# A change to a kernel

A Trainium2 kernel in raw Bass. Each change is traced through the code before it is run; then its result is given, and at the end why.

## The inputs

From the reference program:

~~~python
D_MODEL = 1024
BATCH = 1
SEQ = 2048
DEPTH = 1
DEC_BATCH = 8
DEC_SEQ = 1
PAST_LEN = 16384
PAGE_SIZE = 128
MIX_W = D_MODEL
H_A = D_MODEL // 256
DK = 128
DV = 128
W_A = H_A * DV
QKV_DIM = 2 * H_A * DK + H_A * DV
CONV_W = 4
DN_CHUNK = 64
W_B = MIX_W - W_A
H_B = 4
DH_B = W_B // H_B
GM_CHUNK = 128
D_FF = 4 * D_MODEL
OFF_G = QKV_DIM
OFF_A = OFF_G + W_A
OFF_B = OFF_A + H_A
OFF_U = OFF_B + H_A
OFF_V = OFF_U + W_B
PROJ_DIM = OFF_V + W_B
EPS = 1e-6
kernel_name = "hymba_gdn_gmlp_decode_step"
_drawn_inputs = setup_inputs
def setup_inputs(seed: int = 0) -> dict:
    key = jax.random.key(seed)
    ks = jax.random.split(key, 20)
    f32 = jnp.float32
    def nrm(k, shape, scale):
        return jax.random.normal(k, shape, f32) * scale
    dt = jnp.exp(jax.random.uniform(ks[8], (DEPTH, H_A), f32, math.log(1e-3), math.log(1e-1)))
    return {
        'x_prompt': nrm(ks[0], (BATCH, SEQ, D_MODEL), 1.0),
        'x_sample': nrm(ks[1], (DEC_BATCH, DEC_SEQ, D_MODEL), 1.0),
        'state_delta': nrm(ks[2], (DEPTH, DEC_BATCH, H_A, DK, DV), 0.05),
        'state_conv': nrm(ks[3], (DEPTH, DEC_BATCH, CONV_W - 1, QKV_DIM), 1.0),
        'norm_mix_g': 1.0 + nrm(ks[4], (DEPTH, D_MODEL), 0.05),
        'w_in': nrm(ks[5], (DEPTH, D_MODEL, PROJ_DIM), D_MODEL ** -0.5),
        'conv_w': nrm(ks[6], (DEPTH, CONV_W, QKV_DIM), CONV_W ** -0.5),
        'A_log': jnp.log(jax.random.uniform(ks[7], (DEPTH, H_A), f32, 1.0, 16.0)),
        'dt_bias': dt + jnp.log(-jnp.expm1(-dt)),
        'o_norm_g': 1.0 + nrm(ks[9], (DEPTH, DV), 0.05),
        'v_norm_g': 1.0 + nrm(ks[10], (DEPTH, W_B), 0.05),
        'w_s': nrm(ks[11], (DEPTH, H_B, GM_CHUNK, GM_CHUNK), GM_CHUNK ** -0.5),
        'b_s': 1.0 + nrm(ks[12], (DEPTH, H_B, GM_CHUNK), 0.1),
        'w_o': nrm(ks[13], (DEPTH, MIX_W, D_MODEL), MIX_W ** -0.5),
        'norm_ffn_g': 1.0 + nrm(ks[14], (DEPTH, D_MODEL), 0.05),
        'w_up': nrm(ks[15], (DEPTH, D_MODEL, D_FF), D_MODEL ** -0.5),
        'w_down': nrm(ks[16], (DEPTH, D_FF, D_MODEL), D_FF ** -0.5),
        'norm_f_g': 1.0 + nrm(ks[17], (D_MODEL,), 0.05),
    }
def setup_inputs(seed=0):
    import zlib
    import numpy as np
    out = dict(_drawn_inputs(seed))
    spreads = {}
    factors = {'o_norm_g': 3.177}
    for name, (base, spread) in spreads.items():
        noise = np.random.default_rng([zlib.crc32(name.encode()), seed]).standard_normal(out[name].shape)
        drawn = base * np.exp(spread * noise) if base else spread * noise
        out[name] = __import__('jax').numpy.asarray(drawn.astype(out[name].dtype))
    for name, factor in factors.items():
        out[name] = (out[name] * factor).astype(out[name].dtype)
    return out
~~~

## The kernel

This version passes the check below. Parts that the changes do not touch are left out, as marked.

~~~python
from contextlib import ExitStack
import concourse.bass as bass
from concourse import mybir
F32 = mybir.dt.float32
F32R = mybir.dt.float32r
I32 = mybir.dt.int32
ALU = mybir.AluOpType
ACT = mybir.ActivationFunctionType
AX = mybir.AxisListType
P = 128
D = 1024
KT = D // P
T = 2048
NCH = T // P
NS = 8
# ... lines 16 to 18 left out
HW = H * DK
# ... lines 20 to 24 left out
FF = 4 * D
BLK = 1024
NBT = BLK // P
GH = 2
NG = FF // P // GH
# ... lines 30 to 32 left out
def heads(ap, n=H):
    return ap.rearrange("p (h d) -> p h d", h=n)
# ... lines 35 to 51 left out
def rsqrt(eng, sem, base, r, m, tmp, fused=False):
# ... lines 53 to 76 left out
        last = pe.matmul(out, wh, xh, start=False, stop=stop and k == n - 1, skip_group_check=skip)
    return last
class Stats:
    def __init__(self, c, st, tag, junk):
        self.c, self.junk = c, junk
        self.ss, self.ms, self.rt, self.rs = (st.sb(tag + n, [P, 10]) for n in ("ss", "ms", "rt", "rs"))
        self.squared, self.ms_made, self.refined = c.sem(tag + "squared"), c.sem(tag + "ms_made"), c.sem(tag + "refined")
    def square(self, act, m, col, src, r=P):
        wait(act, self.squared, m)
        act.activation(self.junk[0:r, :], src, ACT.Square, accum_out=self.ss[0:r, col:col + 1]).then_inc(self.squared, 1)
    def scales(self, eng, pair, col, n=2, r=P):
        eng.wait_ge(self.squared, pair * 2 + n)
        cols = slice(col, col + n)
        eng.tensor_scalar(self.ms[0:r, cols], self.ss[0:r, cols], 1.0 / D, EPS, ALU.mult, ALU.add).then_inc(self.ms_made, 1)
        eng.wait_ge(self.ms_made, pair + 1)
        rsqrt(eng, self.refined, pair * RSQRT_STEPS, self.rs[0:r, cols], self.ms[0:r, cols], self.rt[0:r, cols])
    def scaled(self, eng, pair, col, out, src, gain, r=P):
        eng.wait_ge(self.refined, (pair + 1) * RSQRT_STEPS)
        return eng.scalar_tensor_tensor(out=out, in0=src, scalar=self.rs[0:r, col:col + 1], in1=gain[0:r, :],
                                        op0=ALU.mult, op1=ALU.mult)
# ... lines 97 to 99 left out
        self.gain, self.xn, self.hi, self.lo, self.bank, self.two_banks = gain, xn, hi, lo, bank, two_banks
# ... lines 101 to 113 left out
    def cut_hi(self, act, m, k, cols, r=P):
# ... lines 115 to 118 left out
    def cut_lo(self, dve, m, k, cols, r=P):
# ... lines 120 to 125 left out
class Stage:
    def __init__(self, nc, stack):
        self.nc, self.stack = nc, stack
    def sb(self, name, shape, dt=F32):
        return self.stack.enter_context(self.nc.sbuf_tensor(name, shape, dt))
# ... lines 131 to 151 left out
    sb, sem = st.sb, c.sem
# ... lines 153 to 179 left out
HALF = P // 2
# ... lines 181 to 265 left out
class Keys:
    def __init__(self, c, io, room, bank, ga_exp):
        self.c, self.io, self.bank, self.ga_exp = c, io, bank, ga_exp
        tile = lambda n: room[:, n * HW:(n + 1) * HW]
        self.kt, self.em, self.nm = [tile(0), tile(1)], [tile(2), tile(3)], [tile(4), tile(5)]
        self.blk = room[:, 0:HALF * HALF].rearrange("p (i j) -> p i j", j=HALF)
# ... lines 272 to 286 left out
    def store(self, sp, n):
        sp.wait_ge(self.s["n_made"], n + 1)
        nm, stored = heads(self.nm[n % 2]), self.s[f"n_stored{n % 2}"]
# ... lines 290 to 318 left out
    def scale(self, dve, n):
        c, s, nm, bank = self.c, self.s, self.nm[n % 2], self.bank[n % 2]
# ... lines 321 to 338 left out
        for h in range(H):
            ins = dve.scalar_tensor_tensor(out=head(nm, h), in0=head(bank, h), scalar=c.negb[:, n, h:h + 1],
# ... lines 341 to 345 left out
        blk, s = self.blk, self.s
        if j == 1:
            dve.wait_ge(s["blk_loaded"], 16)
        rows, cols = HALF - 1 - j, j
# ... lines 350 to 357 left out
def project(c, io, stack):
    nc, sem, psum = c.nc, c.sem, c.psum
    st = Stage(nc, stack)
    sb = st.sb
# ... lines 362 to 372 left out
    xn = room[:, 0:2 * D].rearrange("p (a d) -> p a d", a=2)
    gain, junk = room[:, 2 * D:3 * D], room[:, 3 * D:4 * D]
# ... lines 375 to 378 left out
    xs_loaded, gain_loaded = sem("xs_loaded"), sem("gain_loaded")
# ... lines 380 to 401 left out
    with nc.Block() as block:
# ... lines 403 to 449 left out
        def split_hi(eng, t):
# ... lines 451 to 453 left out
            eng.activation(w_hi[t % 2][:, :, 0:m], w_raw[:, t % 2, :, 0:m], ACT.Copy).then_inc(whi_made, 1)
# ... lines 455 to 464 left out
        def _(eng):
# ... lines 466 to 483 left out
            for t in range(NT):
# ... lines 485 to 493 left out
                for g, cols, bank in blocks():
                    eng.wait_ge(p_ready, t * NB5 + g + 1)
                    m = min(cols.stop, T) - cols.start
                    if kind == "ab":
                        ins = eng.activation(c.ab[:, cols], bank[0:2 * H, :], ACT.Copy)
                    elif kind == "conv":
                        ins = eng.activation(line[:, 3 + cols.start:3 + cols.start + m], bank[:, 0:m], ACT.Copy)
                    else:
                        ins = eng.activation(y[:, cols.start:cols.start + m], bank[:, 0:m],
                                             ACT.Silu if kind == "gate" else ACT.Copy)
                    if g == NB5 - 1 and kind != "ab":
                        ins = eng.activation(c.p_s[:, f:f + 1, :], bank[:, m:].unsqueeze(1), ACT.Copy)
                    ins.then_inc(bank_free, 1)
# ... lines 507 to 512 left out
        def _(eng):
            def split_lo(t):
                eng.wait_ge(whi_made, t + 1)
                m = width(t)
                eng.tensor_tensor(w_lo[t % 2][:, :, 0:m], w_raw[:, t % 2, :, 0:m], w_hi[t % 2][:, :, 0:m].bitcast(F32),
                                  ALU.subtract).then_inc(wlo_made, 1)
# ... lines 519 to 525 left out
            def convolve(t, f):
# ... lines 527 to 530 left out
                for j in range(1, 4):
                    eng.wait_ge(conv, (t - 1) * 3 + j)
                    ins = eng.scalar_tensor_tensor(out=y[:], in0=line[:, j:j + T], scalar=tap(j), in1=y[:],
                                                   op0=ALU.mult, op1=ALU.add)
                    if j == 3:
                        ins.then_inc(conv_made, 1)
                    else:
                        ins.then_inc(conv, 1)
                eng.tensor_copy(c.tail[:, f:f + 1, :], line[:, T:T + 3].unsqueeze(1)).then_inc(tail_made, 1)
            eng.wait_ge(gain_loaded, 16)
# ... lines 541 to 548 left out
            eng.tensor_copy(c.taps[:], psum[7][:, 0:NCONV * 28].rearrange("p (f r) -> p f r", r=28)).then_inc(taps_made, 1)
# ... lines 550 to 597 left out
def mix_constants(c, io, ws):
    nc, sem, psum = c.nc, c.sem, c.psum
# ... lines 600 to 607 left out
        eng.affine_select(out=ws, in_=ws, compare_op=ALU.is_ge, fill=0.0, base=0,
                          pattern=[[0, H], [-1, P]], channel_multiplier=1).then_inc(masked, 1)
# ... lines 610 to 614 left out
    def dve(eng):
        eng.wait_ge(turned, 1)
        eng.tensor_copy(c.wsT[:], psum[3][:, :]).then_inc(copied, 1)
# ... lines 618 to 620 left out
def mix(c, io, stack):
    nc, sem, psum = c.nc, c.sem, c.psum
    st = Stage(nc, stack)
    sb = st.sb
# ... lines 625 to 633 left out
    junk, junk_q, vt, gt, gb, dif, emQ, eg = (sb(n, [P, HW]) for n in ("junk", "junk_q", "vt", "gt", "gb", "dif", "emQ", "eg"))
# ... lines 635 to 643 left out
    S, ga = c.S, c.ga
# ... lines 645 to 663 left out
    def by_head(pe, bank, lhsT, rhs, opens=True, closes=True, group=False):
# ... lines 665 to 669 left out
        hi, lo, bank, cols = oT_hi[o % 2], oT_lo[o % 2], (bG, bH)[half], slice(half * 512, (half + 1) * 512)
# ... lines 671 to 677 left out
        last = three_pass(pe, bank, [(hi[:, k, :], lo[:, k, :], c.wo_hi[:, k, cols], c.wo_lo[:, k, cols])
                                     for k in (range(H, KT) if part == 0 else range(H))], start=part == 0, stop=part == 1)
        if part == 1:
            last.then_inc(s["wo_ready"], 1)
    def pe_pass(pe, n):
# ... lines 683 to 739 left out
        if F:
# ... lines 741 to 746 left out
            last.then_inc(s["y_ready"], 1)
    def x1_add(dve, o, half):
        cols = slice(half * 512, (half + 1) * 512)
# ... lines 750 to 752 left out
        dve.tensor_tensor(x1[o % 2][:, cols], (bG, bH)[half], xres[o % 2][:, cols], ALU.add).then_inc(s["x1_made"], 1)
    def build_u(dve, f):
# ... lines 755 to 757 left out
        for b in range(2):
# ... lines 759 to 762 left out
            ins = dve.transpose(u[up:up + q32, :, low:low + q32], t[low:low + q32, :, 0:q32])
        ins.then_inc(s["u_turned"], 1)
    def dve_pass(dve, n):
# ... lines 766 to 769 left out
        if L:
            dve.wait_ge(s["p_ready"], q + 1)
            dve.wait_ge(s["av_made"], q + 1)
            for h in range(H):
                ins = dve.scalar_tensor_tensor(out=head(R, h), in0=head(bO, h), scalar=c.negg[:, q, h:h + 1],
                                               in1=head(av, h), op0=ALU.mult, op1=ALU.add)
            ins.then_inc(s["r_made"], 1)
        if O:
            dve.wait_ge(s["oTa_hi"], o + 1)
            dve.tensor_tensor(oT_lo[o % 2][:, 0:H, :], heads(bX), oT_hi[o % 2][:, 0:H, :].bitcast(F32),
                              ALU.subtract).then_inc(s["oTa_lo"], 1)
        if L:
            dve.wait_ge(s["gm_ready"], q + 1)
            wait(dve, s["oTb_lo"], q)
            dve.tensor_tensor(ob[:], bF, c.b_row[:], ALU.add).then_inc(s["ob_sum"], 1)
# ... lines 785 to 793 left out
        if L:
            dve.wait_ge(s["oTb_hi"], q + 1)
            dve.tensor_tensor(oT_lo[q % 2][:, H:KT, :], heads(ob[:]), oT_hi[q % 2][:, H:KT, :].bitcast(F32),
                              ALU.subtract).then_inc(s["oTb_lo"], 1)
            dve.wait_ge(s["sd_ready"], q + 1)
            for h in range(H):
                ins = dve.scalar_tensor_tensor(out=head(S, h), in0=head(S, h), scalar=ga[:, q, 5, h:h + 1], in1=head(bX, h),
                                               op0=ALU.mult, op1=ALU.add)
            ins.then_inc(s["s_updated"], 1)
            dve.wait_ge(s["o_squared"], q + 1)
            dve.wait_ge(s["epsq_made"], q + 1)
            dve.scalar_tensor_tensor(out=ms[:, 0:H], in0=oss[:], scalar=1.0 / DK, in1=epsq[q % 2][:],
                                     op0=ALU.mult, op1=ALU.add).then_inc(s["ms_made"], 1)
        if F:
            dve.wait_ge(s["vb_squared"], f + 1)
            dve.tensor_scalar(ms[:, H:H + 1], ss8[:], 1.0 / HW, EPS, ALU.mult, ALU.add).then_inc(s["ms_made"], 1)
# ... lines 810 to 812 left out
        if L:
            wait(dve, s["oT_ready"], q)
            dve.tensor_tensor(heads(oa[:]), heads(bO), along(rs[:, 0:H]), ALU.mult).then_inc(s["oa_part"], 1)
        if F:
# ... lines 817 to 819 left out
            dve.tensor_tensor(heads(av[:]), heads(vt[:]), along(c.alpha[:, f, :]), ALU.mult).then_inc(s["av_made"], 1)
            dve.wait_ge(s["q_squared"], f + 1)
            dve.tensor_scalar(epsq[f % 2][:], ssq[:], EPS, DK * EPS, ALU.add, ALU.mult).then_inc(s["epsq_made"], 1)
        if F:
# ... lines 824 to 828 left out
            dve.wait_ge(s["y_ready"], f + 1)
            dve.tensor_copy(heads(U[0:HALF, :])[:, :, HALF:P], heads(bY[0:HALF, 0:H * HALF])).then_inc(s["u_final"], 1)
    def act_pass(act, n):
# ... lines 832 to 839 left out
        if O:
            act.wait_ge(s["oT_ready"], o + 1)
            wait(act, s["wo_ready"], 2 * (o - 1))
            act.activation(oT_hi[o % 2][:, 0:H, :], heads(bX), ACT.Copy).then_inc(s["oTa_hi"], 1)
        if F:
            act.wait_ge(s["pt_v"], f + 1)
            wait(act, s["av_made"], f)
            act.activation(vt[:], bD, ACT.Copy).then_inc(s["v_copied"], 1)
            act.wait_ge(s["pt_g"], f + 1)
            wait(act, s["gg_made"], f)
            act.activation(gt[:], bE, ACT.Copy).then_inc(s["g_copied"], 1)
        if L:
            act.wait_ge(s["w_ready"], q + 1)
            wait(act, s["sd_ready"], q)
            act.activation(w[:], bY, ACT.Copy).then_inc(s["w_made"], 1)
            act.wait_ge(s["ob_made"], q + 1)
            wait(act, s["wo_ready"], 2 * (q - 1))
            act.activation(oT_hi[q % 2][:, H:KT, :], heads(ob[:]), ACT.Copy).then_inc(s["oTb_hi"], 1)
            act.wait_ge(s["o_ready"], q + 1)
            for h in range(H):
                ins = act.activation(head(sqo, h), head(bO, h), ACT.Square, accum_out=oss[:, h:h + 1])
            ins.then_inc(s["o_squared"], 1)
        if F:
            act.wait_ge(s["pt_k"], f + 1)
            for h in range(H):
                ins = act.activation(head(kd[f % 2], h), head(bE, h), ACT.Copy, scale=ga[:, f, 4, h:h + 1])
            ins.then_inc(s["kd_made"], 1)
            act.wait_ge(s["pt_b"], f + 1)
            wait(act, s["ms_made"], 2 * f)
            act.activation(junk[:], bF, ACT.Square, accum_out=ss8[:]).then_inc(s["vb_squared"], 1)
            act.wait_ge(s["pt_q"], f + 1)
            wait(act, s["epsq_made"], f)
            for h in range(H):
                ins = act.activation(head(junk_q, h), head(bD, h), ACT.Square, accum_out=ssq[:, h:h + 1])
            ins.then_inc(s["q_squared"], 1)
            act.wait_ge(s["x_ready"], f + 1)
            act.activation(xs[:], bY[0:HALF, 0:H * HALF], ACT.Copy).then_inc(s["xs_made"], 1)
    def pool_pass(pool, n):
# ... lines 878 to 882 left out
        if F:
            pool.wait_ge(s["gb_loaded"], 16 * (f + 1))
            pool.tensor_tensor(heads(dif[:]), heads(gb[:]), along(ga[:, f, 2, :]), ALU.subtract).then_inc(s["dif_made"], 1)
# ... lines 886 to 898 left out
        if F:
            pool.wait_ge(s["g_copied"], f + 1)
            pool.tensor_tensor(heads(gg[f % 2][:]), heads(gt[:]), across(c.o_gain[:]), ALU.mult).then_inc(s["gg_made"], 1)
    def load_raw(sp, f):
        wait(sp, s["u_turned"], f - 1)
        wait(sp, s["y_ready"], f - 1)
        for b in range(2):
            sp.dma_start(heads(T64[f % 2][b * HALF:(b + 1) * HALF, :]), tv[b, f]).then_inc(s["t64_loaded"], 16)
        sp.dma_start(N21[f % 2][HALF:P, :], io["n21_dram"][f]).then_inc(s["n21_loaded"], 16)
        wait(sp, s["qk_ready"], f - 1)
        wait(sp, s["qe_made"], f - 1)
        sp.dma_start(heads(qt[f % 2][:]), raw_tile(f, 0)).then_inc(s["qt_loaded"], 16)
# ... lines 911 to 915 left out
        sp.dma_start(heads(kt[f % 2][:]), raw_tile(f, 1)).then_inc(s["kt_loaded"], 16)
        for tile, group, loaded, turned in ((vraw, 2, "v_loaded", "pt_v"), (graw, 3, "gate_loaded", "pt_g"),
                                            (braw, 5, "vb_loaded", "pt_b")):
            wait(sp, s[turned], f)
            sp.dma_start(heads(tile[:]), raw_tile(f, group)).then_inc(s[loaded], 16)
# ... lines 921 to 923 left out
    def sp_pass(sp, n):
# ... lines 925 to 934 left out
        if n < NCH:
            wait(sp, s["ob_made"], n - 1)
            sp.dma_start(heads(ut[n % 2][:]), raw_tile(n, 4)).then_inc(s["ut_loaded"], 16)
# ... lines 938 to 942 left out
    def cut_w_o_hi(act, k):
        act.wait_ge(wo_loaded[k % 2], 16 * (k // 2) + 16)
        act.activation(c.wo_hi[:, k, :], wo_raw[k % 2], ACT.Copy).then_inc(wo_hi_made, 1)
    def cut_w_o_lo(dve, k):
        dve.wait_ge(wo_hi_made, k + 1)
        dve.tensor_tensor(c.wo_lo[:, k, :], wo_raw[k % 2], c.wo_hi[:, k, :].bitcast(F32), ALU.subtract).then_inc(wo_lo_made, 1)
    with nc.Block() as block:
        @block.sync
        def _(sp):
# ... lines 952 to 958 left out
            sp.dma_start(io["new_delta_prompt"][0, 0].rearrange("h k v -> k h v"), heads(S[:])).then_inc(s["delta_stored"], 16)
# ... lines 960 to 991 left out
def sample(c, io, stack):
    nc, sem, psum = c.nc, c.sem, c.psum
    st = Stage(nc, stack)
    sb = st.sb
    N = NS
# ... lines 997 to 1004 left out
    acc, part = sb("s_acc", [P, NCONV, N]), sb("s_part", [P, NCONV, N])
# ... lines 1006 to 1009 left out
    sq = sb("s_sq", [N, 3 * HW])
# ... lines 1011 to 1022 left out
    bank = [b[0:N, :] for b in psum]
# ... lines 1024 to 1028 left out
    with nc.Block() as block:
        @block.sync
        def _(eng):
# ... lines 1032 to 1038 left out
            eng.dma_start(io["new_conv_sample"][0, :, 0:2, :], io["state_conv"][0, :, 1:3, :]).then_inc(s["stored"], 16)
            eng.wait_ge(s["rows_made"], 6)
            eng.dma_start(io["new_conv_sample"][0, :, 2, :], rows[:]).then_inc(s["stored"], 16)
            eng.dma_start(io["new_conv_prompt"][0, 0], prow[:]).then_inc(s["stored"], 16)
            eng.wait_ge(s["tok_made"], 1)
            eng.dma_start(io["new_gmlp_v_sample"][0, :, 0, :], tok[5][:]).then_inc(s["stored"], 16)
            eng.wait_ge(s["outer_added"], 8)
            eng.dma_start(io["new_delta_sample"][0].rearrange("b h k v -> k (b h) v"), states[:]).then_inc(s["stored"], 16)
            eng.wait_ge(s["stored"], 16 * 5)
        @block.tensor
        def _(pe):
# ... lines 1050 to 1054 left out
            pe.transpose(bank[6][:, 0:8], c.ab[:, T:TW], c.ident[0:8, 0:8]).then_inc(s["ab_turned"], 1)
# ... lines 1056 to 1070 left out
            pe.matmul(psum[3][:, 0:N * H], c.ones[0:N, :], egm[:].rearrange("t b h -> t (b h)"), start=True, stop=True).then_inc(s["eg_ready"], 1)
# ... lines 1072 to 1096 left out
            for half in range(2):
                cols = slice(half * 512, (half + 1) * 512)
                three_pass(pe, y_banks[half], [(oT_hi[:, k, :], oT_lo[:, k, :], c.wo_hi[:, k, cols], c.wo_lo[:, k, cols])
                                               for k in range(KT)]).then_inc(s["y_ready"], 1)
# ... lines 1101 to 1111 left out
        def _(act):
# ... lines 1113 to 1119 left out
            for i, bk in enumerate((0, 1, 5)):
                act.activation(sq[:, i * HW:(i + 1) * HW], bank[bk], ACT.Square).then_inc(s["squared"], 1)
            act.wait_ge(g_made, 1)
            own_a.did(act, act.activation(eg[:], g[:, 0, :], ACT.Exp))
            act.activation(egm[:, 0, :], eg[:], ACT.Copy).then_inc(s["rest_made"], 1)
            act.wait_ge(s["o_summed"], 1)
            act.activation(sq[:, 0:HW], o[:], ACT.Square).then_inc(s["osq"], 1)
            act.wait_ge(s["oT_ready"], 1)
            act.activation(oT_hi[:], psum[7][:, 0:KT * N].rearrange("p (k t) -> p k t", k=KT), ACT.Copy).then_inc(s["oT_hi_made"], 1)
        @block.vector
        def _(dve):
# ... lines 1131 to 1138 left out
            dve.tensor_tensor(acc[:], acc[:], part[:], ALU.add).then_inc(s["acc_made"], 1)
            dve.wait_ge(s["raw_turned"], 1)
            for i in range(3):
                dve.tensor_copy(rows[:, i * 512:(i + 1) * 512], bank[i]).then_inc(s["rows_made"], 1)
                dve.tensor_copy(prow[:, i * 512:(i + 1) * 512], psum[3 + i][0:3, :]).then_inc(s["rows_made"], 1)
# ... lines 1144 to 1150 left out
            dve.tensor_scalar(ms[:, 8:9], ss[:, 8:9], 1.0 / HW, EPS, ALU.mult, ALU.add).then_inc(s["ms_made"], 1)
# ... lines 1152 to 1166 left out
            for h in range(H):
                dve.tensor_tensor(km[:, h], kT[:, h, :].unsqueeze(1).to_broadcast([P, N, N]), c.eye8[:], ALU.mult)
                ins = dve.tensor_tensor(qm[:, h], qT[:, h, :].unsqueeze(1).to_broadcast([P, N, N]), c.eye8[:], ALU.mult)
            ins.then_inc(s["masks_made"], 1)
            dve.wait_ge(s["eg_ready"], 1)
            dve.tensor_copy(egb[:], psum[3][:, 0:N * H].rearrange("p (b h) -> p b h", h=H)).then_inc(s["egb_made"], 1)
# ... lines 1173 to 1185 left out
            dve.tensor_tensor(o[:], o[:], qk_prod[:], ALU.add).then_inc(s["o_summed"], 1)
# ... lines 1187 to 1191 left out
            dve.tensor_scalar(oms[:], oss[:], 1.0 / DK, EPS, ALU.mult, ALU.add).then_inc(s["oms_made"], 1)
# ... lines 1193 to 1196 left out
            def update(u):
# ... lines 1198 to 1201 left out
                dve.tensor_tensor(part_s, outer_banks[u % 4].rearrange("p (b v) -> p b v", b=4), part_s,
                                  ALU.add).then_inc(s["outer_added"], 1)
# ... lines 1204 to 1206 left out
            dve.tensor_tensor(oT_lo[:], psum[7][:, 0:KT * N].rearrange("p (k t) -> p k t", k=KT), oT_hi[:].bitcast(F32),
                              ALU.subtract).then_inc(s["oT_lo_made"], 1)
            for u in range(4):
                update(u)
            for half in range(2):
                cols = slice(half * 512, (half + 1) * 512)
                dve.wait_ge(s["y_ready"], half + 1)
                did(dve.tensor_tensor(c.x_s[:, cols], y_banks[half], c.x_s[:, cols], ALU.add))
            for u in range(4, 8):
                update(u)
def ffn(c, io, stack):
    nc, sem, psum = c.nc, c.sem, c.psum
    st = Stage(nc, stack)
# ... lines 1220 to 1225 stand in the diff
    h_lo = sb("h_lo", [P, KT, W], F32R)
    up_raw = sb("up_raw", [P, 2, KT, P])
    dn_raw = sb("dn_raw", [P, D])
    up_hi = [sb(f"up_hi{i}", [P, KT, P], F32R) for i in range(2)]
# ... lines 1230 to 1237 stand in the diff
    relu = sb("relu", [P, NZ * ZW])
    sqr = sb("sqr", [P, ZW])
# ... lines 1240 to 1246 stand in the diff
    out_made = [sem(f"out_made{b}") for b in range(2)]
    row_scaled = sem("row_scaled")
    stored = [sem(f"stored{i}") for i in range(2)]
# ... lines 1250 to 1255 stand in the diff
    UNITS = (2 * NBT, 2 * NBT + 2)
    def slot(blk, m):
        return acc[:, (blk * NBT + m) % ACCS, :]
    def zblocks(blk, i):
# ... lines 1260 to 1271 stand in the diff
        @block.sync
        def _(eng):
            def load_rows(blk, m):
                row = blk * BLK + m * P
                eng.dma_start(slot(blk, m), io["x1_dram"][row:row + P, :]).then_inc(acc_loaded[blk][m % 4], 16)
            def store_rows(blk, m):
                row = blk * BLK + m * P
                eng.wait_ge(out_made[blk], m + 1)
                eng.dma_start(io["y_prompt"][0, row:row + P, :], slot(blk, m)).then_inc(stored[m % 2], 16)
            def weights(tn, p, up, dn):
                if up is not None:
                    eng.wait_ge(s["up_lo_made"], tn + 1)
                    eng.dma_start(up_raw[:, p], w_up[:, :, bass.ds(up * P, P)]).then_inc(up_loaded[p], 16)
                if dn is not None:
                    eng.wait_ge(s["dn_lo_made"], tn + 1)
                    eng.dma_start(dn_raw[:], w_down[bass.ds(dn * P, P), :]).then_inc(s["dn_loaded"], 16)
            eng.dma_start(gain[:], io["norm_ffn_g"][0:1, :].to_broadcast([P, D])).then_inc(s["gain_loaded"], 16)
# ... lines 1289 to 1296 left out
            eng.dma_start(fgain[:], io["norm_f_g"].rearrange("(a d) -> a d", a=1).to_broadcast([P, D])).then_inc(s["fgain_loaded"], 16)
            for m in range(4):
                load_rows(1, m)
            for blk in range(2):
# ... lines 1301 to 1304 left out
                if blk == 0:
                    weights(NTL - 2, 0, 0, NTL - 1)
                    weights(NTL - 1, 1, 1, 0)
                    for m in range(NBT):
                        if 2 <= m < 6:
                            eng.wait_ge(stored[m % 2], 16 * (m // 2))
                            load_rows(1, m + 2)
                        elif m >= 6:
                            eng.wait_ge(stored[m % 2], 16 * (m // 2))
                        if m < 4:
                            store_rows(0, m)
                        elif m == 5:
                            store_rows(0, 4)
                            store_rows(0, 5)
                        elif m > 5:
# ... lines 1320 to 1332 stand in the diff
            for pair in range(NBT // 2):
                norms[0].scales(pool, pair, 2 * pair)
            norms[1].scales(pool, 0, 0)
            norms[1].scales(pool, 1, 2)
            pool.wait_ge(s["fgain_loaded"], 16)
            for pair in range(2):
                finals[0].scales(pool, pair, 2 * pair)
                for m in (2 * pair, 2 * pair + 1):
                    row = slot(0, m)
                    pool.tensor_tensor(row, row, finals[0].rs[:, m:m + 1].to_broadcast([P, D]), ALU.mult).then_inc(row_scaled, 1)
                    pool.wait_ge(row_scaled, m + 1)
                    pool.tensor_tensor(row, row, fgain[:], ALU.mult).then_inc(out_made[0], 1)
            norms[1].scales(pool, 2, 4)
            norms[1].scales(pool, 3, 6)
# ... lines 1347 to 1355 stand in the diff
                act.wait_ge(up_loaded[p], (t - p) * 8 + 16)
                wait(act, s["z_ready"], (t - 1) * NZ + 1)
                act.activation(up_hi[p][:], up_raw[:, p], ACT.Copy).then_inc(s["up_hi_made"], 1)
            def group(blk, gi, par, last):
                for j in range(GH):
                    t = blk * NTL + gi * GH + j
                    if not (last and blk == 1 and j == GH - 1):
                        up_hi_cut(t + 1, (j + 1) % 2)
                    act.wait_ge(s["dn_loaded"], t * 16 + 16)
                    act.wait_ge(s["y_ready"], outputs_before(blk, gi) + 1)
                    act.activation(dn_hi[:, j, :], dn_raw[:], ACT.Copy).then_inc(s["dn_hi_made"], 1)
                    for b, cols, bank in zblocks(blk, par * GH + j):
                        q = t * NZ + b
                        act.wait_ge(s["z_ready"], q + 2)
                        act.wait_ge(s["sqr_made"], q + 1)
                        rl = relu[:, cols]
                        act.activation(rl, bank, ACT.Relu).then_inc(s["relu_made"], 1)
                        act.wait_ge(s["relu_made"], q + 1 + ZB)
                        act.activation(z_hi[:, j, cols], rl, ACT.Square).then_inc(s["zhi_made"], 1)
            def square(blk, m):
# ... lines 1376 to 1385 stand in the diff
            for m in range(NBT):
                if m % 2 == 0 and m + 2 < NBT:
                    square(0, m + 2)
                    square(0, m + 3)
                cut_hi(0, m)
            with act.Fori(0, NG // 2 - 1) as ii:
                for par in range(2):
                    group(0, ii * 2 + par, par, False)
            group(0, NG - 2, 0, False)
            group(0, NG - 1, 1, True)
            act.wait_ge(s["sqr_made"], NTL * NZ + 2)
            act.wait_ge(s["zhi_made"], NTL * NZ)
            for m in range(4):
                square(1, m)
            act.wait_ge(norms[1].squared, 4)
            for m in range(NBT):
# ... lines 1402 to 1404 left out
            act.wait_ge(finals[0].squared, NBT)
            for m in (4, 5):
                square(1, m)
            cut_hi(1, 4)
            for m in (6, 7):
                square(1, m)
            norms[1].square(act, NBT, NBT, c.x_s[:], NS)
            for m in range(5, NBT):
                cut_hi(1, m)
            norms[1].cut_hi(act, NBT, 0, slice(BLK, W), NS)
            act.wait_ge(norms[1].squared, NBT + 1)
            with act.Fori(0, NG // 2 - 1) as ii:
                for par in range(2):
                    group(1, ii * 2 + par, par, False)
            group(1, NG - 2, 0, False)
# ... lines 1420 to 1429 stand in the diff
                dve.wait_ge(s["up_hi_made"], t + 1)
                dve.tensor_tensor(up_lo[p][:], up_raw[:, p], up_hi[p][:].bitcast(F32), ALU.subtract).then_inc(s["up_lo_made"], 1)
            def add(blk, gi, unit):
                u, toks, half, bank, dst = unit
                dve.wait_ge(s["y_ready"], outputs_before(blk, gi) + u + 2)
                dve.tensor_tensor(dst, bank, dst, ALU.add).then_inc(s["y_added"], 1)
            def group(blk, gi, par, last):
                for j in range(GH):
                    t = blk * NTL + gi * GH + j
                    if not (last and blk == 1 and j == GH - 1):
                        up_lo_cut(t + 1, (j + 1) % 2)
                    dve.wait_ge(s["dn_hi_made"], t + 1)
                    dve.tensor_tensor(dn_lo[:, j, :], dn_raw[:], dn_hi[:, j, :].bitcast(F32), ALU.subtract).then_inc(s["dn_lo_made"], 1)
                    for b, cols, bank in zblocks(blk, par * GH + j):
                        q = t * NZ + b
                        dve.wait_ge(s["relu_made"], q + 1 + ZB)
                        dve.wait_ge(s["zlo_made"], q + 1)
                        sq = sqr[:, 0:cols.stop - cols.start]
# ... lines 1448 to 1454 stand in the diff
            def normalise(blk, m):
                norms[blk].normalise(dve, m, m, m // 2, m, slot(blk, m))
            def finish(blk, m):
                row = slot(blk, m)
# ... lines 1459 to 1468 stand in the diff
                if m + 1 < NBT:
                    normalise(0, m + 1)
                cut_lo(0, m)
            with dve.Fori(0, NG // 2 - 1) as ii:
                for par in range(2):
                    group(0, ii * 2 + par, par, False)
            group(0, NG - 2, 0, False)
            group(0, NG - 1, 1, True)
            us = units(0)
            for m in range(NBT):
                add(0, NG - 1, us[2 * m])
                add(0, NG - 1, us[2 * m + 1])
# ... lines 1481 to 1485 left out
            for m in range(4, NBT):
                if m + 1 < NBT:
                    normalise(1, m + 1)
                else:
                    norms[1].normalise(dve, NBT, 0, NBT // 2, NBT, c.x_s[:], NS)
                cut_lo(1, m)
            norms[1].cut_lo(dve, NBT, 0, slice(BLK, W), NS)
            for m in range(4, NBT):
                finish(0, m)
            with dve.Fori(0, NG // 2 - 1) as ii:
                for par in range(2):
                    group(1, ii * 2 + par, par, False)
            group(1, NG - 2, 0, False)
            group(1, NG - 1, 1, True)
# ... lines 1500 to 1511 stand in the diff
                b, cols, bank = zb
                pe.wait_ge(s["relu_made"], t * NZ + b + 1)
                three_pass(pe, bank, [(up_hi[p][:, k, :], up_lo[p][:, k, :], h_hi[:, k, cols], h_lo[:, k, cols])
                                      for k in range(KT)]).then_inc(s["z_ready"], 1)
            def up_tile(blk, gi, par, j):
                t = blk * NTL + gi * GH + j
                pe.wait_ge(s["up_lo_made"], t + 1)
                for zb in zblocks(blk, par * GH + j):
                    up_block(t, j % 2, zb)
# ... lines 1521 to 1528 stand in the diff
                before = outputs_before(blk, gi)
                pe.wait_ge(s["zlo_made"], t * NZ + (GH - 1) * NZ + 1)
                pe.wait_ge(s["dn_lo_made"], t + GH - 1)
                pe.wait_ge(s["y_added"], before + 1)
                for unit in us[0:ZB]:
                    down(unit, range(GH - 1), True, False)
                pe.wait_ge(s["zlo_made"], t * NZ + GH * NZ + 1)
                pe.wait_ge(s["dn_lo_made"], t + GH)
                for unit in us[0:ZB]:
                    down(unit, [GH - 1], False, True).then_inc(s["y_ready"], 1)
                for unit in us[ZB:]:
                    pe.wait_ge(s["y_added"], before + unit[0] - ZB + 2)
                    down(unit, range(GH), True, True).then_inc(s["y_ready"], 1)
                    if between and unit[0] % 2:
                        between(unit[0] // 2)
            def group(blk, gi, par):
                for j in range(GH):
                    up_tile(blk, gi, par, j)
                down_group(blk, gi)
            def turn(blk, m):
                norms[blk].turn(pe, m, m % 4)
            def first_block(blk, b):
                zb = zblocks(blk, 0)
                tiles = (3, 6, NBT)[b]
                if b == 0:
# ... lines 1554 to 1559 stand in the diff
            for blk in range(2):
                if blk == 0:
                    for m in range(4):
                        turn(0, m)
                first_block(blk, 0)
                for m in range(4, NBT):
                    turn(blk, m)
                    if m == 6:
                        first_block(blk, 1)
                if blk == 1:
                    norms[1].turn(pe, NBT, 0, NS)
# ... lines 1571 to 1574 left out
                with pe.Fori(1, NG // 2 - (1 if blk == 0 else 0)) as ii:
                    for par in range(2):
                        group(blk, ii * 2 + par, par)
                if blk == 0:
# ... lines 1579 to 1581 left out
                    pe.wait_ge(s["relu_made"], NTL * NZ + ZB)
                    down_group(0, NG - 1, lambda m: turn(1, m - 2) if 2 <= m < 6 else None)
def build(nc, named):
    with ExitStack() as stack:
        c, io = Shared(), named
# ... lines 1587 to 1592 left out
        def use(st):
            mine = []
            def sem(name):
                mine.append(st.enter_context(nc.semaphore(name)))
# ... lines 1597 to 1609 left out
            zeroing.append((st, zero))
        use(stack)
        io["p_dram"] = nc.dram_tensor("p_dram", (NF * P, T), F32).ap()
        io["x1_dram"] = nc.dram_tensor("x1_dram", (T, D), F32).ap()
        io["g_dram"] = nc.dram_tensor("g_dram", (NCH * H, P), F32).ap()
        io["n_dram"] = nc.dram_tensor("n_dram", (2 * H * NCH, HALF * HALF), F32).ap()
        io["n21_dram"] = nc.dram_tensor("n21_dram", (NCH, HALF, H * HALF), F32).ap()
        io["t_dram"] = nc.dram_tensor("t_dram", (2 * H * NCH, HALF * HALF), F32).ap()
# ... lines 1618 to 1624 stand in the diff
            c.upto = keep.sb("upto", [P, P])
            c.eye8 = keep.sb("eye8", [P, NS, NS])
            c.p_s = keep.sb("p_s", [P, NF, NS])
            c.tail = keep.sb("tail", [P, NCONV, 3])
            c.taps = keep.sb("taps", [P, NCONV, 28])
            c.ab_room = keep.sb("ab", [P, TW])
            c.ab = c.ab_room[0:2 * H, :]
            c.ga = keep.sb("ga", [P, NCH, 6, H])
            c.alpha, c.negb, c.negg = (keep.sb(n, [P, NCH, H]) for n in ("alpha", "negb", "negg"))
# ... lines 1634 to 1640 left out
                c.S = k2.sb("S", [P, HW])
# ... lines 1642 to 1671 left out
    arrays, io = {}, {}
# ... lines 1673 to 1675 left out
        io[name] = nc.dram_tensor(f"in_{name}_dram", a.shape, _mybir.dt.from_np(a.dtype), kind="ExternalInput").ap()
    for name, shape in _OUTS:
        io[name] = nc.dram_tensor(f"out_{name}_dram", shape, _mybir.dt.float32, kind="ExternalOutput").ap()
# ... lines 1679 to 1681 left out
~~~

## The check

Each version is built for the chip and then run in the instruction-level simulator with its race detector on. The run must end, and the outputs must be finite and agree with the reference within bounds. A version can fail by a data race, a semaphore race, a deadlock, NaN or inf, wrong values, a read of memory that it has not written, or a refusal by the build. The simulator fills memory that was never written with NaN and refuses most reads of bytes that still belong to an earlier tile.

## Change 1, to the kernel above

~~~diff
--- before.py
+++ after.py
@@ -1220,6 +1220,7 @@
     sb = lambda name, shape, dt=F32: st.sb("f_" + name, shape, dt)
     n = NS
     W = BLK + n
+    PAD = 32
     ACCS = 12
     acc = sb("acc", [P, ACCS, D])
     h_hi = sb("h_hi", [P, KT, W], F32R)
@@ -1230,8 +1231,9 @@
     up_lo = [sb(f"up_lo{i}", [P, KT, P], F32R) for i in range(2)]
     dn_hi = sb("dn_hi", [P, GH, D], F32R)
     dn_lo = sb("dn_lo", [P, GH, D], F32R)
-    z_hi = sb("z_hi", [P, GH, W], F32R)
-    z_lo = sb("z_lo", [P, GH, W], F32R)
+    z = sb("z", [P, GH, 2 * (BLK + PAD)], F32R)
+    z_hi, z_sample, z_lo = z[:, :, 0:W], z[:, :, BLK:BLK + 2 * PAD], z[:, :, BLK + 2 * PAD:]
+    s_acc = c.x_s_room
     NZ = 3
     ZW = W // NZ
     ZB = 4
@@ -1240,7 +1242,7 @@
     xn = sb("xn", [P, 2, D])
     gain, fgain = sb("gain", [P, D]), sb("fgain", [P, D])
     names = """up_loaded0 up_loaded1 dn_loaded up_hi_made up_lo_made dn_hi_made dn_lo_made z_ready relu_made zhi_made
-        sqr_made zlo_made y_ready y_added gain_loaded fgain_loaded""".split()
+        sqr_made zlo_made y_ready y_added gain_loaded fgain_loaded z_padded s_saved s_zeroed s_placed low_moved s_summed s_final s_stored""".split()
     s = {nm: sem("f_" + nm) for nm in names}
     up_loaded = [s["up_loaded0"], s["up_loaded1"]]
     acc_loaded = [[sem(f"acc_loaded{b}_{i}") for i in range(4)] for b in range(2)]
@@ -1250,6 +1252,8 @@
     junk = relu[:, 0:D]
     norms = [Norm(c, st, f"fn{b}_", gain, junk, xn, h_hi, h_lo, lambda k, half: psum[2 + half], True) for b in range(2)]
     finals = [Stats(c, st, f"ff{b}_", junk) for b in range(2)]
+    final_s = Stats(c, st, "ffs_", xn[:, 1, :])
+    s_low = xn[0:n, 0, :]
     w_up = io["w_up"][0].rearrange("(k p) n -> p k n", p=P)
     w_down = io["w_down"][0]
     NTL = FF // P
@@ -1260,12 +1264,13 @@
         ends = (ZW, 2 * ZW, W if blk else BLK)
         return [(b, slice(b * ZW, ends[b]), psum[(i * NZ + b) % ZB][:, 0:ends[b] - b * ZW]) for b in range(NZ)]
     def units(blk):
-        out = [(u, slice((u // 2) * P, (u // 2 + 1) * P), u % 2, psum[ZB + u % ZB][:, :],
-                slot(blk, u // 2)[:, (u % 2) * 512:(u % 2 + 1) * 512]) for u in range(2 * NBT)]
-        if blk == 1:
-            out += [(u, slice(BLK, W), u % 2, psum[ZB + u % ZB][0:n, :], c.x_s[:, (u % 2) * 512:(u % 2 + 1) * 512])
-                    for u in range(2 * NBT, UNITS[1])]
+        before = 2 * blk
+        out = sample_units() if blk == 1 else []
+        out += [(u + before, slice((u // 2) * P, (u // 2 + 1) * P), u % 2, psum[ZB + (u + before) % ZB][:, :],
+                 slot(blk, u // 2)[:, (u % 2) * 512:(u % 2 + 1) * 512]) for u in range(2 * NBT)]
         return out
+    def sample_units():
+        return [(u, None, u, psum[ZB + u][0:2 * PAD, :], s_acc[:, u * 512:(u + 1) * 512]) for u in range(2)]
     def outputs_before(blk, gi):
         return (NG * UNITS[0] if blk else 0) + gi * UNITS[blk]
     with nc.Block() as block:
@@ -1320,13 +1325,13 @@
                             store_rows(0, m)
                 else:
                     weights(2 * NTL - 2, 0, None, NTL - 1)
+            eng.wait_ge(s["s_final"], 1)
+            eng.dma_start(io["y_sample"].rearrange("b s d -> (b s) d"), s_acc[0:n, :]).then_inc(s["s_stored"], 16)
             for m in range(NBT):
                 eng.wait_ge(stored[m % 2], 16 * (NBT // 2 + m // 2))
                 store_rows(1, m)
-            eng.wait_ge(out_made[1], NBT + 1)
+            eng.wait_ge(s["s_stored"], 16)
             eng.wait_ge(stored[0], 16 * NBT)
-            eng.dma_start(io["y_sample"].rearrange("b s d -> (b s) d"), c.x_s[:]).then_inc(stored[0], 16)
-            eng.wait_ge(stored[0], 16 * NBT + 16)
             eng.wait_ge(stored[1], 16 * NBT)
         @block.gpsimd
         def _(pool):
@@ -1347,9 +1352,9 @@
             norms[1].scales(pool, 4, 8, 1, NS)
             finals[0].scales(pool, 2, 4)
             finals[0].scales(pool, 3, 6)
+            final_s.scales(pool, 0, 0, 1, NS)
             for pair in range(NBT // 2):
                 finals[1].scales(pool, pair, 2 * pair)
-            finals[1].scales(pool, NBT // 2, NBT, 1, NS)
         @block.scalar
         def _(act):
             def up_hi_cut(t, p):
@@ -1376,10 +1381,14 @@
                 act.wait_ge(acc_loaded[blk][m % 4], 16 * (m // 4) + 16)
                 norms[blk].square(act, m, m, slot(blk, m))
             def finished_square(blk, m):
-                act.wait_ge(s["y_added"], outputs_before(blk, NG - 1) + 2 * m + 3)
+                act.wait_ge(s["y_added"], outputs_before(blk, NG - 1) + 2 * blk + 2 * m + 3)
                 finals[blk].square(act, m, m, slot(blk, m))
             def cut_hi(blk, m):
                 norms[blk].cut_hi(act, m, m % 4, slice(m * P, (m + 1) * P))
+            act.activation(z_sample, heads(c.ident[:], GH), ACT.Copy, scale=0.0).then_inc(s["z_padded"], 1)
+            act.activation(s_low, c.x_s[:], ACT.Copy).then_inc(s["s_saved"], 1)
+            act.wait_ge(s["s_zeroed"], 1)
+            act.activation(c.x_s[:], s_low, ACT.Copy).then_inc(s["s_placed"], 1)
             square(0, 0)
             square(0, 1)
             up_hi_cut(0, 0)
@@ -1420,10 +1429,12 @@
             group(1, NG - 1, 1, True)
             act.wait_ge(s["sqr_made"], 2 * NTL * NZ + 2)
             act.wait_ge(s["zhi_made"], 2 * NTL * NZ)
+            act.wait_ge(s["y_added"], outputs_before(1, NG - 1) + 3)
+            act.activation(s_low, s_acc[PAD:PAD + n, :], ACT.Copy).then_inc(s["low_moved"], 1)
+            act.wait_ge(s["s_summed"], 1)
+            final_s.square(act, 0, 0, s_acc[0:n, :], NS)
             for m in range(NBT):
                 finished_square(1, m)
-            act.wait_ge(s["y_added"], outputs_before(1, NG) + 1)
-            finals[1].square(act, NBT, NBT, c.x_s[:], NS)
         @block.vector
         def _(dve):
             def up_lo_cut(t, p):
@@ -1448,7 +1459,12 @@
                         dve.tensor_tensor(sq, relu[:, cols], relu[:, cols], ALU.mult).then_inc(s["sqr_made"], 1)
                         dve.wait_ge(s["zhi_made"], q + 1)
                         dve.wait_ge(s["sqr_made"], q + 3)
-                        dve.tensor_tensor(z_lo[:, j, cols], sq, z_hi[:, j, cols].bitcast(F32), ALU.subtract).then_inc(s["zlo_made"], 1)
+                        if cols.stop > BLK:
+                            ends = slice(BLK, W)
+                            dve.tensor_tensor(z_sample[:, j, PAD:PAD + n], sq[:, BLK - cols.start:], z_hi[:, j, ends].bitcast(F32), ALU.subtract)
+                        cols = slice(cols.start, min(cols.stop, BLK))
+                        dve.tensor_tensor(z_lo[:, j, cols], sq[:, 0:cols.stop - cols.start], z_hi[:, j, cols].bitcast(F32),
+                                          ALU.subtract).then_inc(s["zlo_made"], 1)
                 if not last:
                     for unit in units(blk):
                         add(blk, gi, unit)
@@ -1459,10 +1475,13 @@
                 finals[blk].scaled(dve, m // 2, m, row, row, fgain).then_inc(out_made[blk], 1)
             def cut_lo(blk, m):
                 norms[blk].cut_lo(dve, m, m % 4, slice(m * P, (m + 1) * P))
+            dve.wait_ge(s["s_saved"], 1)
+            dve.memset(s_acc[:], 0.0).then_inc(s["s_zeroed"], 1)
             dve.sem_inc(s["zlo_made"], 1)
             dve.sem_inc(s["sqr_made"], 2)
             dve.sem_inc(s["y_added"], 1)
             dve.wait_ge(s["gain_loaded"], 16)
+            dve.wait_ge(s["s_placed"], 1)
             normalise(0, 0)
             up_lo_cut(0, 0)
             for m in range(NBT):
@@ -1500,12 +1519,16 @@
             for unit in units(1):
                 add(1, NG - 1, unit)
                 u = unit[0]
-                if u % 4 == 3 and u > 4:
-                    finish(1, (u - 7) // 2)
-                    finish(1, (u - 7) // 2 + 1)
+                if u == 3:
+                    dve.wait_ge(s["low_moved"], 1)
+                    dve.tensor_tensor(s_acc[0:n, :], s_acc[0:n, :], s_low, ALU.add).then_inc(s["s_summed"], 1)
+                elif u % 4 == 1 and u > 6:
+                    if u == 9:
+                        final_s.scaled(dve, 0, 0, s_acc[0:n, :], s_acc[0:n, :], fgain, NS).then_inc(s["s_final"], 1)
+                    finish(1, (u - 9) // 2)
+                    finish(1, (u - 9) // 2 + 1)
             finish(1, NBT - 2)
             finish(1, NBT - 1)
-            finals[1].scaled(dve, NBT // 2, NBT, c.x_s[:], c.x_s[:], fgain, NS).then_inc(out_made[1], 1)
         @block.tensor
         def _(pe):
             def up_block(t, p, zb):
@@ -1521,8 +1544,23 @@
             def down(unit, js, first, last):
                 u, toks, half, bank, _ = unit
                 cols = slice(half * 512, (half + 1) * 512)
+                if toks is None:
+                    return down_sample(bank, js, cols, first, last)
                 return three_pass(pe, bank, [(z_hi[:, j, toks], z_lo[:, j, toks], dn_hi[:, j, cols], dn_lo[:, j, cols]) for j in js],
                                   start=first, stop=last)
+            def down_sample(bank, js, cols, first, last):
+                for j in js:
+                    both = lambda: pe.matmul(bank, z_sample[:, j, :], dn_hi[:, j, cols], start=first and j == 0,
+                                             stop=last and j == GH - 1, skip_group_check=True)
+                    high = lambda: pe.matmul(bank[0:PAD, :], z_sample[:, j, 0:PAD], dn_lo[:, j, cols], start=False, stop=False,
+                                             skip_group_check=True)
+                    if j == 0:
+                        both()
+                        ins = high()
+                    else:
+                        high()
+                        ins = both()
+                return ins
             def down_group(blk, gi, between=None):
                 us = units(blk)
                 t = blk * NTL + gi * GH
@@ -1554,6 +1592,7 @@
                     pe.wait_ge(s["up_lo_made"], blk * NTL + 1)
                 pe.wait_ge(norms[blk].lo_made, 2 * tiles + (2 if b == 2 and blk == 1 else 0))
                 up_block(blk * NTL, 0, zb[b])
+            pe.wait_ge(s["z_padded"], 1)
             pe.sem_inc(s["relu_made"], ZB)
             pe.sem_inc(s["z_ready"], 1)
             pe.sem_inc(s["y_ready"], 1)
@@ -1618,7 +1657,8 @@
         c.psum = [stack.enter_context(nc.psum_tensor(f"bank{i}", [P, 512], F32)) for i in range(8)]
         keep = Stage(nc, stack)
         c.ident = keep.sb("ident", [P, P])
-        c.x_s = keep.sb("x_s", [NS, D])
+        c.x_s_room = keep.sb("x_s", [HALF, D])
+        c.x_s = c.x_s_room[0:NS, :]
         with ExitStack() as mixing:
             keep = Stage(nc, mixing)
             c.ones = keep.sb("ones", [P, P])
~~~

### Trace

1. Hunks in order.
 - `PAD = 32` is added.
 - `z_hi` and `z_lo` become views of one tile `z` of [128, 2, 2112]. `z_sample` is columns 1024:1088 and `s_acc` is `c.x_s_room`.
 - Eight semaphores are added.
 - `final_s` and `s_low` are added, both living in `xn`.
 - `units(1)` puts two sample units first, on banks 4 and 5 with 64 rows.
 - SP stores `y_sample` after `s_final`, on `s_stored`.
 - Pool gets `final_s.scales`.
 - ACT gets pad, save, place, low move and sample square.
 - DVE gets memset, a split z_lo write, summing and new finish points.
 - PE gets `down_sample` and the `z_padded` wait.
 - `x_s` grows to 64 rows.

2. Views. W = 1032, so `z_hi` is 0:1032, `z_sample` 1024:1088 and `z_lo` 1088:2112, which is 1024 wide. The sample's high part is columns 1024:1032, or `z_sample[0:8]`. The low part is `PAD:PAD+n`, columns 1056:1064. Prompt tokens use `toks` up to 1024, so `z_lo` suffices. The overlap of `z_hi` and `z_sample` is the intended eight columns.

3. Space, per partition.
 - acc 49152, h 66048, up_raw 8192, dn_raw 4096, up_hi and up_lo 16384, dn 16384, z 16896.
 - relu 4128, sqr 1376, xn 8192, gains 8192, five Stats of 160 = 800.
 - ident 512, x_s 4096.
 - The sum is 204448 against about 212992 usable. Growth is 384 + 160 bytes, because more partitions of `x_s` cost nothing per partition. About 8.5 KB remains for what the left-out lines hold.
 - Eleven semaphores are added; their total cannot be formed here.

4. Are the pad columns written before PE reads them? ACT copies `heads(c.ident[:], GH)`, [128, 2, 64], with scale 0.0 into `z_sample`, the same shape. PE waits `z_padded` before `pe.sem_inc(s["relu_made"], ZB)`. ACT and DVE write z only after `relu_made >= q + 1 + ZB`, which includes that seed, so later overwrites of columns 1024:1032 and 1056:1064 are ordered after the pad. In block 0, b = 2 covers 688:1024 and leaves the pad alone.

5. DVE split, block 1, b = 2: cols 688:1032, `sq` 344 wide, `sq[:, 336:]` 8 wide, `ends` 1024:1032 and output `z_sample[:, j, 32:40]`; the shapes agree. Then cols becomes 688:1024 with `sq[:, 0:336]`. In block 0 cols stays 688:1024, 336 wide. The sample write carries no increment; the next DVE write carries `zlo_made`. The Trainium skill's VectorE page says that the queue is strict FIFO and that an op starts only after the pipe of the one before has emptied, so the increment on the later op follows the sample write. The page warns of same-engine stale reads, but the reader here is PE, behind the wait.

6. May DVE overwrite the low columns while PE still reads the last group? ACT waits `y_ready >= outputs_before(blk, gi) + 1` before `dn_hi`, which counts every unit of the earlier group and the seed. DVE waits `dn_hi_made` before its z writes, and ACT's own z writes follow in its queue.

7. `down_sample`. Units 0 and 1 lie inside `us[0:ZB]`. First call js = [0]: `both` with start True over 64 rows, then `high` on rows 0:32, start False. Second call js = [1]: `high`, then `both` with stop True, returned and given `y_ready`. By the Trainium skill's PSUM page a starting matmul clears the bits of the bank over the quadrants it writes, then sets them; the 64-row write covers quadrants 0 and 1, so `high` accumulates. Rows 0:8 hold hi·hi + hi·lo and rows 32:40 lo·hi: the three products. The waits `zlo_made >= t * NZ + 4` and `dn_lo_made >= t + 1` cover j = 0, and the second pair covers j = 1.

8. Bank reuse. Unit u uses bank 4 + u % 4 and list index equals u. For u = 4 the wait is before + 2: seed plus unit 0 added. For u = 17 it is before + 15: units 0 to 13. Across groups, 16 and 17 leave banks 4 and 5 in use, but `y_added >= before + 1` requires all earlier adds.

9. Startup on `x_s`. ACT saves rows 0:8 into `xn[0:8, 0]`; DVE waits `s_saved`, clears 64 rows and signals; ACT waits `s_zeroed`, places the rows back and increments `s_placed`; DVE waits that before `normalise(0, 0)` writes `xn`. The save-to-place read on ACT is ordered through DVE. Do block 0 adds touch `s_acc`? No: `units(0)` has no sample units. So `norms[1].square` and the sample normalise see the original rows, and block 1 adds come after `y_ready`, which depends on them. Rows 8:32 and 40:64 are cleared before the adds read them.

10. Tail, with base = `outputs_before(1, NG - 1)`. After unit u, `y_added` is base + u + 2. ACT's low move waits base + 3, that is unit 1. It copies rows 32:40 to `xn[0:8, 0]`, whose last reader was PE's sample turn before block 1's matmuls. At u = 3 DVE waits `low_moved`; the low move needs no add after unit 1, so no cycle forms. That wait also orders DVE's re-read of rows 0:8. Both inputs start at partition 0.

11. Final scaling. `s_summed` lets ACT square rows 0:8 into `xn[:, 1]`; Pool's `final_s.scales` is pair 0, n = 1, threshold 1. DVE consumes it at u = 9. For `finish(1, 1)` there, ACT waits base + 2 + 2 + 3 = base + 7, met after unit 5. At u = 13, m = 3 needs base + 11, unit 9. At u = 17, m = 5 needs base + 15, unit 13. Finishes cover 0 to 7. `fgain` is ordered by Pool's earlier wait.

12. SP. Does waiting `s_final` before block 1 stores starve anyone? All weights are loaded by then and `s_final` needs no store. No write after `final_s.scaled` touches `s_acc`, so the DMA, behind `s_final`, reads settled bytes. `stored` now ends at 16 × 8 = 128 per semaphore without the sample's 16, matching `16 * NBT`; `s_stored` has its own wait. `out_made[1]` ends at 8 and the largest wait is 8.

13. Weighing. The riskiest access is the unsignalled `z_sample` low write read by PE; the following `zlo_made` on the same in-order queue closes it. The low move across partitions is closed by the base + 3 wait. No fault is found, and the remaining risk sits in left-out lines that use `c.x_s` as a view. The forecast is that the version passes.

Verdict before the run: it passes the check (chance of passing: 85 in 100).

### Result

The version passed the check. It also gave the right result on a Trainium2 chip.

## Why change 1 passed

A near version failed with a data race:

~~~text
RaceCondition: Single-core race (core 0)
WRITE(f_relu) without proper synchronization with prior op WRITE(f_relu) which is Activation instruction #1194, but this WRITE is only synchronized with Activation instructions through #1193.
Prior Instruction I-12641 : ACT Activation wait:S[f_s_summed]>=1 out=[dt.float32@f_relu_set:[[1032, 8], [1, 1024]], dt.float32@ffs_ss_set:[[10, 8], [1, 1]]] in=[dt.float32@x_s_set:[[1024, 8], [1, 1024]], 0, 1, 0] func=ActivationFunctionType.Square  update:S[ffs_squared]++1
[cut]
~~~

From that version to this one:

~~~diff
--- before.py
+++ after.py
@@ -1253,5 +1253,5 @@
     norms = [Norm(c, st, f"fn{b}_", gain, junk, xn, h_hi, h_lo, lambda k, half: psum[2 + half], True) for b in range(2)]
     finals = [Stats(c, st, f"ff{b}_", junk) for b in range(2)]
-    final_s = Stats(c, st, "ffs_", junk)
+    final_s = Stats(c, st, "ffs_", xn[:, 1, :])
     s_low = xn[0:n, 0, :]
     w_up = io["w_up"][0].rearrange("(k p) n -> p k n", p=P)
~~~

The place where the near version broke was the scratch output of the sample's square. `final_s.square(act, 0, 0, s_acc[0:n, :], NS)` is followed on ACT by `finished_square(1, 0)`, whose square writes `junk`, that is `relu[:, 0:D]`.

`Stats.square` waits only on its own object's counter, `wait(act, self.squared, m)`. `final_s` and `finals[1]` have different `squared` semaphores, and m = 0 asks for no earlier square. The `y_added` wait of `finished_square` counts DVE adds and does not imply that the sample square is done.

The passing line `final_s = Stats(c, st, "ffs_", xn[:, 1, :])` gives the sample square bytes outside `relu`, apart from `s_low` in `xn[0:n, 0, :]`. No later printed instruction writes them.

The near version passed `junk`. Its message names the earlier write: the Square waiting on `f_s_summed`, output `f_relu`, 8 rows of 1024. The later write to `f_relu` is not named; likely it is `finals[1]`'s first square. "Only synchronized ... through #1193" says that nothing covered #1194.

The rule, from the message: two ACT instructions that write the same bytes need a wait or an explicit drain between them, even though they are on one engine.

The trace in hindsight. The forecast was right. Step 11 came nearest: it noted the square going "into xn[:, 1]", but never asked which other square shares that scratch, the one risk the near run exposes. Step 13 put the risk elsewhere.

Step 5 is false in "VectorE page says that the queue is strict FIFO": the TensorE and PSUM pages say that; the VectorE page gives the pipe drain, and adds that a next op that is not held starts earlier, so "only after the pipe of the one before has emptied" is too strong as well. Step 1 is false in "both living in `xn`": only the scratch output of `final_s` lies there, while its `ss`, `ms`, `rt` and `rs` are new tiles. Step 10 is false in "before block 1's matmuls": `first_block(blk, 0)` and `first_block(blk, 1)` are issued before `norms[1].turn(pe, NBT, 0, NS)`; only the later up matmuls and the down matmuls follow it.

Step 3's remainder and step 10's last reader of `xn` rest on left-out lines. The pass settles space, build legality and the unsignalled `z_sample` write for the checker; the chip run gave right values.

To carry over. When a change adds a second statistics object that discards its output into shared scratch, check that the semaphore each write waits on covers the other object's writes, on the same engine too, or that the scratch bytes are separate.
